# A change to a kernel

A Trainium2 kernel in raw Bass. Each change is traced through the code before it is run; then its result is given, and at the end why.

## The inputs

From the reference program:

~~~python
D_MODEL = 2048
BATCH = 1
SEQ = 256
DEPTH = 1
SSM_WIDTH = D_MODEL // 2
SSM_GROUP = 16
SSM_GROUPS = SSM_WIDTH // SSM_GROUP
SSM_STATE = 64
ATTN_WIDTH = D_MODEL - SSM_WIDTH
HEAD_DIM = 128
N_HEADS = ATTN_WIDTH // HEAD_DIM
DILATED_BRANCHES = ((128, 1), (512, 4), (2048, 16))
FFN_HIDDEN = ((8 * D_MODEL + 3 * 256 - 1) // (3 * 256)) * 256
IN_PROJ_WIDTH = SSM_WIDTH + 3 * ATTN_WIDTH
N_MOD = 6
DT_MIN = 1e-3
DT_MAX = 1e-1
NORM_EPS = 1e-6
MASK_VALUE = -1e30
CHUNK = 64
N_META = 16
D_MIX = D_MODEL
D_POOL = D_MIX // 2
POOL_WINDOWS = (2, 4, 8, 16)
N_POOL_GROUPS = len(POOL_WINDOWS)
POOL_GROUP = D_POOL // N_POOL_GROUPS
D_ATT = D_MIX - D_POOL
N_HEADS_2 = D_ATT // HEAD_DIM
D_IN = D_POOL + 3 * D_ATT + N_HEADS_2
D_FF = ((8 * D_MODEL // 3 + 255) // 256) * 256
Q_BLOCK = 128
EPS = 1e-6
_drawn_inputs = setup_inputs
def setup_inputs(seed=0):
    out = dict(first_inputs(seed))
    for name, value in second_inputs(seed + 1).items():
        if name != "x":
            out[name + "_2"] = value
    return out
def setup_inputs(seed=0):
    import zlib
    import numpy as np
    out = dict(_drawn_inputs(seed))
    spreads = {}
    factors = {'norm1_w': 8.0,
     'ssm_a_re': 64.0,
     'ssm_a_im': 64.0,
     'ssm_log_dt': 64.0,
     'ssm_b_re': 64.0,
     'ssm_b_im': 64.0,
     'ssm_c_re': 64.0,
     'ssm_c_im': 64.0,
     'q_norm_w': 8.0,
     'k_norm_w': 8.0,
     'norm2_w': 8.0,
     'ffn1_norm_2': 11.368,
     'q_norm_2': 128.667,
     'k_norm_2': 101.287,
     'ffn2_norm_2': 10.932,
     'mix_norm_2': 4.001,
     'b_forget_2': 33.024,
     'pool_scale_2': 8.0}
    for name, (base, spread) in spreads.items():
        noise = np.random.default_rng([zlib.crc32(name.encode()), seed]).standard_normal(out[name].shape)
        drawn = base * np.exp(spread * noise) if base else spread * noise
        out[name] = __import__('jax').numpy.asarray(drawn.astype(out[name].dtype))
    for name, factor in factors.items():
        out[name] = (out[name] * factor).astype(out[name].dtype)
    return out
~~~

## The kernel

This version passes the check below. Parts that the changes do not touch are left out, as marked.

~~~python
from contextlib import ExitStack
import numpy as np
import concourse.bass as bass
from concourse import mybir
F32 = mybir.dt.float32
F32R = mybir.dt.float32r
ALU = mybir.AluOpType
ACT = mybir.ActivationFunctionType
AX_X = mybir.AxisListType.X
P = 128
D = 2048
KT = D // P
QUADS = KT // 4
SEQ = 256
META = 16
T = META + SEQ
HALFW = D // 2
HEADS = HALFW // P
FF = 5632
GROUP = 512
CK = 4
# ... lines 22 to 24 left out
SSM_TILES = 64 * STATES // P
STEP = 4
STEPS = SEQ // STEP
P_PHI, P_DEC, P_ZRE, P_ZIM, P_ARE, P_AIM, P_ROWS = 0, 1, 2, 3, 4, 8, 12
EPS = 1e-6
# ... lines 30 to 35 left out
SEQ_COLS = slice(META, T)
V_C, V_N1, V_N2, V_F1, V_MIX, V_F2, V_D, V_PS, V_QK = 0, 16, 32, 48, 64, 80, 96, 104, 112
V_ROWS = 116
SHIFT1, SCALE1, GATE1, SHIFT2, SCALE2, GATE2 = 0, 16, 32, 48, 64, 80
C_IDENT, C_ONES, C_ONEHOT, C_END = 0, 128, 256, 256 + HEADS * HEADS
# ... lines 41 to 45 left out
    sel = np.zeros((HEADS, HEADS, P), np.float32)
    for h in range(HEADS):
        sel[h, h] = 1.0
    dist, mult, mask = [], [], []
# ... lines 50 to 67 left out
        self.name, self.iters, self.groups, self.cpg, self.order = name, iters, groups, cpg, order
        self.body = len(order)
        self.per = {k: order.count(k) for k in "SV"}
        self.n0 = tally["n"]
        self.before = {k: tally[k] for k in "SV"}
# ... lines 73 to 86 left out
    def add(name, iters, groups, cpg, order=None):
# ... lines 88 to 105 left out
def build(nc, a, out):
    phases = plan()
    byname = {p.name: p for p in phases}
    order = {p.name: i for i, p in enumerate(phases)}
    stack = ExitStack()
    with stack:
# ... lines 112 to 115 left out
        def at(name, shape, dt=F32, offset=None):
            n = 4 * int(np.prod(shape[1:]))
            if offset is None:
                offset = cursor[0]
                cursor[0] += (n + 63) // 64 * 64
                assert cursor[0] <= base + slab_bytes, (name, cursor[0] - base, slab_bytes)
            return nc.alloc_sbuf_tensor_at(name, shape, dt, offset=offset)
# ... lines 123 to 126 left out
        res = at("res", [P, KT, T])
        act_at = cursor[0]
        act_hi = at("act_hi", [P, KT, T], F32R)
        act_lo = at("act_lo", [P, KT, T], F32R)
        hid_at = cursor[0]
        hid_hi = at("hid_hi", [P, KT, T], F32R)
        hid_lo = at("hid_lo", [P, KT, T], F32R)
        two_at = cursor[0]
        sig = at("sig", [P, 4, T])
        val = at("val", [P, 4, T])
        proj_at = cursor[0]
        proj = at("proj", [P, 32, T])
        ssq_at = cursor[0]
        ssq = at("ssq", [P, QUADS, T])
        rstd = at("rstd", [P, T])
# ... lines 142 to 144 left out
        mod = at("mod", [P, 96])
        bada = at("bada", [P, 96])
        gain = at("gain", [P, KT])
# ... lines 148 to 150 left out
        hs = at("hs", [P, 5, 32])
        ident = const[:, C_IDENT:C_IDENT + P]
        ones = const[:, C_ONES:C_ONES + P]
        def onehot(h):
            return const[:, C_ONEHOT + HEADS * h:C_ONEHOT + HEADS * (h + 1)]
        xin = at("xin", [P, 2, D], offset=hid_at)
        metain = at("metain", [META, D], offset=hid_at + 16384)
        vin = at("vin", [V_ROWS, P], offset=hid_at + 24576)
        badain = at("badain", [96, P], offset=hid_at + 24576 + 512)
# ... lines 160 to 166 stand in the diff
                "s": [two_at, two_at + 8704], "t": [act_at, act_at + 34816]}
        def over(which, name, shape, dt=F32):
            n = (4 * int(np.prod(shape[1:])) + 63) // 64 * 64
# ... lines 170 to 172 left out
            return at(name, shape, dt, offset=o)
# ... lines 174 to 206 left out
        sel = over("m", "sel", [HEADS, HEADS, P])
# ... lines 208 to 220 left out
        proj_r = at("proj_r", [P, 32, T], F32R, offset=proj_at)
# ... lines 222 to 226 left out
        mult = at("mult", [P, 384], offset=pw_at + 4 * 384 * HEADS)
# ... lines 228 to 234 left out
        ps = stack.enter_context(nc.psum_tensor("ps", [P, 8, 512], F32))
        def sem(name):
            return stack.enter_context(nc.semaphore(name))
        raw_landed = [sem(f"raw_landed{i}") for i in range(RING)]
        hi_ready, lo_ready = sem("hi_ready"), sem("lo_ready")
        chunk_done = sem("chunk_done")
        bank_free = [sem("bank_free_a"), sem("bank_free_b")]
        sig_ready, glu_mul, hid_step, hid_ready = sem("sig_ready"), sem("glu_mul"), sem("hid_step"), sem("hid_ready")
        gate_mul, next_hi_ready = sem("gate_mul"), sem("next_hi_ready")
        act_ready = sem("act_ready")
        sq_ready, ssq_ready, ssq_sum = sem("sq_ready"), sem("ssq_ready"), sem("ssq_sum")
        ms_ready, root_ready, norm_val, norm_bias = sem("ms_ready"), sem("root_ready"), sem("norm_val"), sem("norm_bias")
        dve_link, act_link, pool_link = sem("dve_link"), sem("act_link"), sem("pool_link")
        const_in, vec_in, x_in, mix_in = sem("const_in"), sem("vec_in"), sem("x_in"), sem("mix_in")
        x_t, vec_t, vec_copied, cond_ready, mod_ready = sem("x_t"), sem("vec_t"), sem("vec_copied"), sem("cond_ready"), sem("mod_ready")
        res_in, acc_step, mod_sum, mod_read = (sem(n) for n in ("res_in", "acc_step", "mod_sum", "mod_read"))
        par_t, c_turned, c_ready = (sem(n) for n in ("par_t", "c_turned", "c_ready"))
        e_mul, e_pow, e_slot, c_mul, c_pow, c_slot = (sem(n) for n in ("e_mul", "e_pow", "e_slot", "c_mul", "c_pow", "c_slot"))
# ... lines 253 to 268 stand in the diff
        sel_turned = sem("sel_turned")
        fg_mm, fg_step, cq_t, cq_ready = sem("fg_mm"), sem("fg_step"), sem("cq_t"), sem("cq_ready")
        pooled, pmm, pm_val, pm_hi, pm_free = sem("pooled"), sem("pmm"), sem("pm_val"), sem("pm_hi"), sem("pm_free")
        out_t, out_copied, out_done = sem("out_t"), sem("out_copied"), sem("out_done")
# ... lines 273 to 275 left out
        def w_ada(c, col):
            return ada_rows[:, CK * c:CK * c + CK, bass.ds(col, GROUP)]
        def source(name):
# ... lines 279 to 296 left out
            cpg = byname[name].cpg
            per = byname[name].groups
# ... lines 299 to 308 left out
        def stream(sp, name, head=True, rest=True):
# ... lines 310 to 358 left out
        def gather(pe, acc, bank_, col):
            for m in range(4):
                mm = pe.matmul(ps[:, bank_, col + m:col + m + 1], acc[:, P * m:P * m + P], ones[:, 0:1], start=True, stop=True,
                               skip_group_check=True)
            mm.then_inc(mod_sum, 1)
# ... lines 364 to 413 left out
        def group_done(eng, p, it, g):
            eng.wait_ge(chunk_done, p.before["S"] + it * p.per["S"] + (g + 1) * p.cpg)
        def group_index(p, it, g):
            return 1 + p.g0 // 2 + g // 2 + it * (p.groups // 2)
# ... lines 418 to 425 left out
        def products(pe, name, hi, lo, cols, ready, norm=None, beside=None, within=None):
            p = byname[name]
            n = cols.stop - cols.start
            shared = name == "w_in"
            def body(it, norm=None, within=None):
                for j in range(p.per["S"]):
# ... lines 432 to 435 left out
                    if norm and j == 3:
                        norm_pe(pe, norm, 4)
                    if norm and j == 4:
                        pe.wait_ge(ms_ready, NORMS.index(norm) + 1)
                    if beside:
                        beside(it * p.per["S"] + j)
                    if c == 0:
                        pe.wait_ge(bank_free[half], group_index(p, it, g))
# ... lines 444 to 457 stand in the diff
            for it in range(p.iters if beside else 0):
                body(it)
            loop(pe, 1 if norm or within else p.iters if beside else 0, p.iters, body)
        linked = {"dve": 0, "act": 0, "pool": 0}
        def link(eng, which, ins):
            s = {"dve": dve_link, "act": act_link, "pool": pool_link}[which]
            linked[which] += 1
            ins.then_inc(s, 1)
            eng.wait_ge(s, linked[which])
        NORMS = ["norm1", "norm2", "ffn1_2", "mix_2", "ffn2_2"]
        def norm_pe(pe, name, bank_=0):
            i = NORMS.index(name)
            for g in range(QUADS):
                pe.wait_ge(ssq_ready, QUADS * i + g + 1)
                mm = pe.matmul(ps[:, bank_, 0:T], ones, ssq[:, g, :], start=(g == 0), stop=(g == QUADS - 1))
            mm.then_inc(ssq_sum, 1)
        def root_act(act, name):
            act.wait_ge(ms_ready, NORMS.index(name) + 1)
            act.activation(rstd[:, :], rtmp[:, :], ACT.Sqrt).then_inc(root_ready, 1)
        def norm_act(act, name, shift=None):
# ... lines 478 to 492 stand in the diff
            dve.tensor_scalar(rtmp[:, :], ps[:, bank_, 0:T], 1.0 / D, EPS, ALU.mult, ALU.add).then_inc(ms_ready, 1)
        def root_dve(dve, name):
            i = NORMS.index(name)
# ... lines 496 to 525 stand in the diff
        total = 0
        for nm, k in (("norm1", 4), ("mix1", 2), ("norm2", 4), ("ffn1_2", 4), ("mix_2", 4), ("ffn2_2", 4)):
            ACT0[nm] = total
            total += k
        def squares_act(act, q, count, n):
            act.activation(sig[:, :, :], res[:, 4 * q:4 * q + 4, :] if isinstance(q, int) else
                           res[:, bass.ds(4 * q, 4), :], ACT.Square).then_inc(sq_ready, 1)
        def squares_dve(dve, q, count):
            dve.wait_ge(sq_ready, count + 1)
            o = ssq[:, q, :] if isinstance(q, int) else ssq[:, bass.ds(q, 1), :].rearrange("p a n -> p (a n)")
            dve.tensor_reduce(o, sig[:, :, :].rearrange("p t n -> p n t"), AX_X, ALU.add).then_inc(ssq_ready, 1)
        LATER = {"ffn1_2": V_F1, "mix_2": V_MIX, "ffn2_2": V_F2}
# ... lines 538 to 541 left out
        def next_hi(act, name, q):
            for t in range(4):
                k = 4 * q + t
                ins = act.activation(into(name)[0][:, k, :], res[:, k, :], ACT.Copy, scale=vecs[:, LATER[name] + k:LATER[name] + k + 1])
            ins.then_inc(next_hi_ready, 1)
        def next_lo(dve, name, q):
            dve.wait_ge(next_hi_ready, QUADS * list(LATER).index(name) + q + 1)
            for t in range(4):
                k = 4 * q + t
                ins = dve.scalar_tensor_tensor(out=into(name)[1][:, k, :], in0=res[:, k, :], scalar=vecs[:, LATER[name] + k:LATER[name] + k + 1],
                                               in1=into(name)[0][:, k, :].bitcast(F32), op0=ALU.mult, op1=ALU.subtract)
            ins.then_inc(act_ready, 1)
        def squares_next_act(count, name):
            def sq_act(act, p, it, g):
                squares_of(count)(act, p, it, g)
                next_hi(act, name, g + it * p.groups)
            return sq_act
# ... lines 559 to 567 left out
        def scaled_out(dve, p, it, g):
            group_done(dve, p, it, g)
            cols = slice(0, T)
            dst = proj[:, 4 * g:4 * g + 4, cols] if isinstance(it, int) and it == 0 else \
                proj[:, bass.ds(it * (4 * p.groups) + 4 * g, 4), cols]
            dve.tensor_tensor(dst, bank(g % 2, cols), per_token(cols), ALU.mult).then_inc(bank_free[g % 2], 1)
        def step_cols(t):
            return slice(META + STEPS * t, META + STEPS * t + STEPS)
        def copy_out(act, p, it, g):
# ... lines 577 to 579 left out
            if it == 0:
                for t in range(4):
                    for j in range(STEP):
                        ins = act.activation(proj[32 * j:32 * j + 32, 4 * g:4 * g + 4, step_cols(t)],
# ... lines 584 to 642 left out
        def add_dve(scale):
            def evac(dve, p, it, g):
                cols = ffn_cols(p.name) if p.name.startswith("ffn") else SEQ_COLS
                n = cols.stop - cols.start
                group_done(dve, p, it, g)
                for m in range(4):
                    k = 4 * g + m + it * (4 * p.groups)
                    r = tile_ap(res, k, cols)
                    s = scale[1] if scale[0] == "const" else (
                        mod[:, scale[1] + k:scale[1] + k + 1] if isinstance(k, int) else mod[:, bass.ds(scale[1] + k, 1)])
                    ins = dve.scalar_tensor_tensor(out=r, in0=ps[:, 4 * (g % 2) + m, 0:n], scalar=s, in1=r,
                                                   op0=ALU.mult, op1=ALU.add)
                ins.then_inc(bank_free[g % 2], 1)
            return evac
# ... lines 657 to 691 left out
        def ffn_act(act, f, pending, last, norm=None):
            for i in range(len(PARTS)):
                pending = run_phase(act, f"{f}.up{i}", split_hi, bind(act, gate_act), pending,
                                    ahead={5: lambda: root_act(act, norm)} if norm and i == 0 else None)
                e = last if i == len(PARTS) - 1 else nothing
                pending = run_phase(act, f"{f}.down{i}", split_hi, bind(act, e), pending)
            return pending
        def mean_root(dve, norm):
            return {4: lambda: mean_dve(dve, norm, 4), 5: lambda: root_dve(dve, norm)}
        def ffn_dve(dve, f, pending, evac, last, norm=None):
            for i in range(len(PARTS)):
                up = run_phase(dve, f"{f}.up{i}", split_lo, bind(dve, gate_dve), pending, accg2 if f == "ffn1" and i == 0 else None,
                               norm=i == 0 and not norm, ahead=mean_root(dve, norm) if norm and i == 0 else None)
                def settle(up=up, p=byname[f"{f}.down{i}"]):
                    up()
                    if p.g0:
                        for h in range(2):
                            dve.wait_ge(bank_free[h], p.g0 // 2)
                pending = run_phase(dve, f"{f}.down{i}", split_lo, bind(dve, last if i == len(PARTS) - 1 else evac), settle,
                                    ahead={3: lambda: gate2_dve(dve)} if f == "ffn1" and i == 0 else None)
            return pending
        SSM_IN = 16 * 8
        BLOCKS = SSM_TILES // 4
        BASE = 5
# ... lines 716 to 885 left out
        def e_slots(act, i):
            b = i % 2
            if i >= 2:
                act.wait_ge(k_ps, i - 1)
            for h in range(2):
                for r in range(2):
                    ins = act.activation(e_view(b, h, r)[:, :, 3, h, :], bb[half_rows(h), r, four(i), :], ACT.Copy)
            ins.then_inc(e_slot, 1)
        def c_slots(act, i):
            if i:
                act.wait_ge(y_mm, i)
            for h in range(2):
                for r in range(2):
                    ins = act.activation(c_view(h, r)[:, :, 0, h, :], ctr[half_rows(h), r, four(i), :], ACT.Copy)
# ... lines 900 to 915 left out
        def ssm_act(act, m):
# ... lines 917 to 920 left out
            i, slot = ssm_turn(m, 1)
            if slot == 0 and i < BLOCKS:
# ... lines 923 to 925 left out
                act.activation(bt[:, :, :, :].rearrange("p r t n -> p r (t n)"), ps[:, 5:7, :], ACT.Copy).then_inc(bt_ready, 1)
            if slot == 1:
                if i < BLOCKS:
                    tables(act, i)
                if i:
                    act.wait_ge(k_ps, i)
                    if i >= 2:
                        act.wait_ge(y_mm, i - 1)
                    k_ = ps[0:32, 5, :].rearrange("p (t q) -> p t q", t=4)
# ... lines 935 to 948 stand in the diff
            return x.rearrange("p (o t) n -> p o (t n)", o=1).broadcast_to([P, 2, SEQ])
        def states_in(dve, i):
# ... lines 951 to 953 left out
            if i:
                dve.wait_ge(h_ready, i)
            bu = ps[:, 4, :].rearrange("p (r n) -> p r n", r=2)
            dve.tensor_tensor(flat(t1), bu, both(cs), ALU.mult)
            dve.tensor_tensor(flat(t2), bu[:, ::-1, :], both(sn), ALU.mult).then_inc(rot_step, 1)
            dve.wait_ge(rot_step, 4 * i + 1)
            dve.tensor_tensor(t1[:, 0, :, :], t1[:, 0, :, :], t2[:, 0, :, :], ALU.add)
            dve.tensor_tensor(t1[:, 1, :, :], t1[:, 1, :, :], t2[:, 1, :, :], ALU.subtract).then_inc(rot_step, 1)
            dve.wait_ge(rot_step, 4 * i + 2)
            for r in range(2):
                ins = dve.tensor_tensor_scan(flat(gg)[:, r, :], dec[:, :, :].rearrange("p t n -> p (t n)"), flat(t1)[:, r, :],
# ... lines 965 to 975 left out
        def c_powers(dve, i):
# ... lines 977 to 988 left out
            if i:
                dve.wait_ge(y_mm, i)
            for h in range(2):
                dve.tensor_tensor(c_view(h, 0)[:, :, 1:5, h, :], m0[half_rows(h)], m1[half_rows(h)], ALU.add)
                ins = dve.tensor_tensor(c_view(h, 1)[:, :, 1:5, h, :], m2[half_rows(h)], m3[half_rows(h)], ALU.subtract)
            ins.then_inc(c_pow, 1)
        def ssm_dve(dve, m):
            i, slot = ssm_turn(m, 1)
            if slot == 0 and i:
                states_out(dve, i - 1)
            if slot == 1 and i < BLOCKS:
# ... lines 1000 to 1011 stand in the diff
                    pe.wait_ge(t_ready, i - 1)
                for r in range(2):
# ... lines 1014 to 1016 left out
            if slot == 1:
                if i < BLOCKS:
                    pe.wait_ge(bt_ready, i + 1)
                    pe.wait_ge(bank_free[i // 4], group_index(byname["w_in"], 0, i // 4) + 1)
                    if i:
                        pe.wait_ge(rot_step, 4 * (i - 1) + 1)
# ... lines 1023 to 1027 left out
                if i:
# ... lines 1029 to 1031 left out
                    for t in range(4):
                        for r in range(2):
                            pe.matmul(ps[0:32, 5, P * t:P * t + P], eb[:, b, r, t, 96:P], cp[:, r, t, 0:P], start=(r == 0), stop=False)
# ... lines 1035 to 1048 stand in the diff
                    for t in range(4):
                        o = STEPS * t
                        pe.matmul(ps[:, 7, o:o + STEPS], tt[:, t, :], proj[:, i - 1, step_cols(t)], start=True, stop=False)
# ... lines 1052 to 1096 stand in the diff
            def _(sp):
                sp.dma_start(vin[V_C:V_C + 16, :], a["c"].rearrange("a (t p) -> (a t) p", p=P)).then_inc(vec_in, 16)
                for row, nm in ((V_N1, "norm1_w"), (V_N2, "norm2_w"), (V_F1, "ffn1_norm_2"), (V_MIX, "mix_norm_2"), (V_F2, "ffn2_norm_2")):
                    sp.dma_start(vin[row:row + 16, :], a[nm].rearrange("a (t p) -> (a t) p", p=P)).then_inc(vec_in, 16)
                sp.dma_start(vin[V_D:V_D + 8, :], a["ssm_d"][0].rearrange("(t g) c -> t (g c)", t=8)).then_inc(vec_in, 16)
                sp.dma_start(vin[V_PS:V_PS + 8, :], a["pool_scale_2"].rearrange("a (t p) -> (a t) p", p=P)).then_inc(vec_in, 16)
                for i, nm in enumerate(("q_norm_w", "k_norm_w", "q_norm_2", "k_norm_2")):
                    sp.dma_start(vin[V_QK + i:V_QK + i + 1, :], a[nm]).then_inc(vec_in, 16)
                sp.dma_start(badain[:, :], a["b_ada"].rearrange("a (t p) -> (a t) p", p=P)).then_inc(vec_in, 16)
                stream(sp, "ada1")
                stream(sp, "w_in")
                stream(sp, "glu", rest=False)
                sp.wait_ge(x_in, 32)
            @block.scalar
            def _(act):
# ... lines 1112 to 1139 left out
                for q in range(QUADS):
                    v = (sig, val)[q % 2]
                    if q >= 2:
                        act.wait_ge(ssq_ready, q - 1)
                    act.activation(v[:, :, :], res[:, 4 * q:4 * q + 4, :], ACT.Square).then_inc(sq_ready, 1)
                params_act(act)
                act.wait_ge(mix_in, SSM_IN)
                act.activation(cd[:, :, :, :], c_nat[:, :, :, :].rearrange("p r i (o n) -> p (r i) o n", o=1).broadcast_to([P, 16, 2, STATES]),
                               ACT.Copy).then_inc(pre_act, 1)
                act.wait_ge(c_turned, 1)
                for r in range(2):
                    for h in range(2):
                        src = ps[half_rows(h), 2 * r:2 * r + 2, :].rearrange("p b (i q) -> p (b i) q", q=32)[:, :, 16 * h:16 * h + 16]
                        ins = act.activation(ctr[half_rows(h), r, :, :], src, ACT.Copy, scale=(1.0, -1.0)[r])
                ins.then_inc(c_ready, 1)
                params_turned(act)
                root_act(act, "norm1")
# ... lines 1157 to 1162 stand in the diff
                ssm_pool(pool)
            @block.vector
            def _(dve):
                dve.wait_ge(cond_ready, 1)
                def ada_body(it):
                    for j in range(4):
                        condition(dve, byname["ada1"], it, j, acc_of(acc1, it), j)
# ... lines 1170 to 1185 left out
                dve.tensor_tensor(mod[:, 0:32], ps[:, 5, 0:32], bada[:, 0:32], ALU.add).then_inc(bank_free[1], 1)
                dve.wait_ge(bank_free[1], 1)
                dve.tensor_scalar(gain[:, :], mod[:, 16:32], 1.0, None, ALU.add).then_inc(bank_free[0], 1)
                dve.wait_ge(bank_free[0], 1)
                link(dve, "dve", dve.tensor_tensor(gain[:, :], gain[:, :], vecs[:, V_N1:V_N1 + 16], ALU.mult))
# ... lines 1191 to 1196 stand in the diff
            def _(pe):
                pe.wait_ge(const_in, 16)
                pe.wait_ge(vec_in, 16 * 13)
# ... lines 1200 to 1202 left out
                for q in range(QUADS):
# ... lines 1204 to 1312 left out
        def units_act(act, beside=nothing):
# ... lines 1314 to 1333 left out
        def units_dve(dve, beside=nothing):
            normed_dve(dve, 0)
            for s_ in range(len(UNITS) + 3):
# ... lines 1337 to 1349 left out
                if 1 <= s_ <= len(UNITS):
# ... lines 1351 to 1356 left out
                    link(dve, "dve", dve.scalar_tensor_tensor(out=e, in0=e, scalar=1.0, in1=mult[:, P * qt:P * qt + n], op0=ALU.mult,
                                                              op1=ALU.mult, accum_out=st[:, u, 2:3]))
                    link(dve, "dve", dve.reciprocal(st[:, u, 3:4], st[:, u, 2:3]))
                    dve.tensor_scalar(pn[:, u, 0:n], e, st[:, u, 3:4], None, ALU.mult).then_inc(p_norm, 1)
                if s_ % 2 == 0 and s_ // 2 + 1 < HEADS:
                    normed_dve(dve, s_ // 2 + 1)
                if s_ >= 3:
                    h, qt, n, keys, qs = unit(s_ - 3)
# ... lines 1365 to 1375 stand in the diff
                sp.dma_start(dil[:, 2:HEADS, :], bias[:, 2:HEADS, :]).then_inc(bias_in, 16)
            @block.scalar
            def _(act):
                factors_act(act)
                for h in range(2):
                    act.activation(proj[:, 4 * h:4 * h + 4, SEQ_COLS], proj[:, 4 * h:4 * h + 4, SEQ_COLS],
# ... lines 1382 to 1410 stand in the diff
        SPREAD_AT = {12 * (1 + n // 8) + n % 8: n for n in range(16)}
        SCORE_AT = {14 + i + 4 * (i // 8): i for i in range(16)}
# ... lines 1413 to 1811 left out
        def glu_act(act, p, it, g):
            group_done(act, p, it, g)
            if g:
                act.wait_ge(glu_mul, g)
            act.activation(sig[:, :, 0:SEQ], bank(g, SEQ_COLS), ACT.Sigmoid).then_inc(bank_free[g], 1)
        def glu_dve(dve, p, it, g):
            dve.wait_ge(bank_free[g], group_index(p, it, g) + 1)
# ... lines 1819 to 1829 stand in the diff
                    if f:
                        f()
                fs[-1](*second)
            return run
        block = nc.Block()
        with block:
            @block.sync
            def _(sp):
                stream(sp, "w_out")
                sp.dma_start(wf[:, :, :], a["w_in_2"][0][:, 4 * HALFW:4 * HALFW + HEADS].rearrange("(t p) n -> p t n", p=P)).then_inc(wf_in, 16)
                for f in ("ffn1", "ffn2"):
                    for i in range(len(PARTS)):
                        stream(sp, f"{f}.up{i}")
                        stream(sp, f"{f}.down{i}")
                mix_sp(sp)
                for i in range(len(PARTS)):
                    stream(sp, f"ffn3.up{i}")
                    stream(sp, f"ffn3.down{i}")
                for n in range(8):
                    h, g = divmod(n, 4)
                    sp.wait_ge(out_copied, n + 1)
                    sp.dma_start(out[0, P * h:P * h + P, GROUP * g:GROUP * g + GROUP], outb[:, h, GROUP * g:GROUP * g + GROUP]).then_inc(out_done, 16)
                sp.wait_ge(out_done, 16 * 8)
            @block.scalar
# ... lines 1854 to 1860 stand in the diff
                pend()
                for n in range(8):
                    h, g = divmod(n, 4)
                    act.wait_ge(out_t, n + 1)
# ... lines 1865 to 1876 stand in the diff
                def scale2():
                    dve.wait_ge(mod_sum, 20)
# ... lines 1879 to 1885 stand in the diff
                pend = ffn_dve(dve, "ffn3", pend, add_dve(("const", 0.5)), add_dve(("const", 0.5)), "ffn2_2")
# ... lines 1887 to 1900 stand in the diff
                out_products(pe)
                ffn_pe(pe, "ffn3", ACT0["ffn2_2"], "ffn2_2")
                last = byname["ffn3.down2"]
                for half in range(2):
                    pe.wait_ge(bank_free[half], 1 + last.g1 // 2)
                for n in range(8):
                    h, g = divmod(n, 4)
                    for m in range(4):
                        mm = pe.transpose(ps[:, n, P * m:P * m + P], res[:, 4 * g + m, META + P * h:META + P * h + P], ident)
                    mm.then_inc(out_t, 1)
            @block.gpsimd
            def _(pool):
                mix_pool(pool)
# ... lines 1914 to 1931 left out
~~~

## The check

Each version is built for the chip and then run in the instruction-level simulator with its race detector on. The run must end, and the outputs must be finite and agree with the reference within bounds. A version can fail by a data race, a semaphore race, a deadlock, NaN or inf, wrong values, a read of memory that it has not written, or a refusal by the build. The simulator fills memory that was never written with NaN and refuses most reads of bytes that still belong to an earlier tile.

## Change 1, to the kernel above

~~~diff
--- before.py
+++ after.py
@@ -160,7 +160,6 @@
         outb = at("outb", [P, 2, D], offset=hid_at)
         acc1 = at("acc1", [P, 8, GROUP], offset=proj_at)
         accg1 = at("accg1", [P, 2, GROUP], offset=proj_at + 28 * 4 * T)
-        ynat = at("ynat", [P, 8, T], offset=act_at + 17408)
         accg2 = at("accg2", [P, 4, GROUP], offset=proj_at)
         accb2 = at("accb2", [P, 4, GROUP], offset=proj_at + 9216)
         area = {"h": [hid_at, hid_at + 25600], "x": [hid_at + 25600, two_at], "q": [ssq_at, ssq_at + 6 * 4 * T],
@@ -253,16 +252,17 @@
         bt_ps, bt_ready, k_ps, t_ready, s_ready, y_mm = (sem(n) for n in ("bt_ps", "bt_ready", "k_ps", "t_ready", "s_ready", "y_mm"))
         fr_step, fr_ready, tab_step, tab_ready, dec_ready, dd_ready = (sem(n) for n in (
             "fr_step", "fr_ready", "tab_step", "tab_ready", "dec_ready", "dd_ready"))
-        rot_step, g_ready, h_ready, y_ready, y_nat = (sem(n) for n in ("rot_step", "g_ready", "h_ready", "y_ready", "y_nat"))
+        rot_step, g_ready, h_ready, y_ready = (sem(n) for n in ("rot_step", "g_ready", "h_ready", "y_ready"))
         hs_sq, hs_mm, hs_ms, hs_root, hs_rstd, hs_bc, hs_done = (sem(n) for n in (
             "hs_sq", "hs_mm", "hs_ms", "hs_root", "hs_rstd", "hs_bc", "hs_done"))
-        hs_read, kf_t, kf_copied, bias_in, v_half = (sem(n) for n in ("hs_read", "kf_t", "kf_copied", "bias_in", "v_half"))
+        sel_in, kf_t, kf_copied, bias_in, v_half = (sem(n) for n in ("sel_in", "kf_t", "kf_copied", "bias_in", "v_half"))
         v_t, v_copied = sem("v_t"), sem("v_copied")
         score, logit, negmax, expd, wgt, p_norm, p_t, p_copied, pv, pv_hi, pv_free = (sem(n) for n in (
             "score", "logit", "negmax", "expd", "wgt", "p_norm", "p_t", "p_copied", "pv", "pv_hi", "pv_free"))
         pre_act, pre_pool, par_ready, inverse = sem("pre_act"), sem("pre_pool"), sem("par_ready"), sem("inverse")
         gelu_done, y_split, pool_zero = sem("gelu_done"), sem("y_split"), sem("pool_zero")
         wf_split, wf_in = sem("wf_split"), sem("wf_in")
+        norm_tile, res_tile, sq_tile, sum_tile = (sem(n) for n in ("norm_tile", "res_tile", "sq_tile", "sum_tile"))
         tile_done, tile_free = sem("tile_done"), sem("tile_free")
         heads_squared, heads_summed, heads_read, heads_root, heads_rstd, heads_spread, heads_normed = (sem(n) for n in (
             "heads_squared", "heads_summed", "heads_read", "heads_root", "heads_rstd", "heads_spread", "heads_normed"))
@@ -444,14 +444,17 @@
                     if ready(c) is not None:
                         pe.wait_ge(*ready(c))
                     pe.wait_ge(lo_ready, p.before["S"] + it * p.per["S"] + j + 1)
-                    for t in range(CK):
-                        k = CK * c + t
-                        for m in range(4):
+                    final = name == "w_out" and it == p.iters - 1 and j == p.per["S"] - 1
+                    for t, m in [(t, m) for m in range(4) for t in range(CK)] if final else [(t, m) for t in range(CK) for m in range(4)]:
+                            k = CK * c + t
                             o = out_tile(name, half, m, n)
                             whi, wlo = w_hi[j % 2][:, t, P * m:P * m + P], w_lo[j % 2][:, t, P * m:P * m + P]
-                            pe.matmul(o, whi, hi[:, k, cols], start=(k == 0 and not (shared and m % 2)), stop=False)
-                            pe.matmul(o, whi, lo[:, k, cols], start=False, stop=False)
-                            mm = pe.matmul(o, wlo, hi[:, k, cols], start=False, stop=(k == CK * p.cpg - 1 and not (shared and m % 2 == 0)))
+                            hi_, lo_ = (hi[:, k, cols], lo[:, k, cols]) if not callable(hi) else hi(k)
+                            pe.matmul(o, whi, hi_, start=(k == 0 and not (shared and m % 2)), stop=False)
+                            pe.matmul(o, whi, lo_, start=False, stop=False)
+                            mm = pe.matmul(o, wlo, hi_, start=False, stop=(k == CK * p.cpg - 1 and not (shared and m % 2 == 0)))
+                            if final and t == CK - 1 and m < 3:
+                                mm.then_inc(norm_tile, 1)
                     mm.then_inc(chunk_done, 1)
             if norm or within:
                 body(0, norm, within)
@@ -478,15 +481,10 @@
             i = NORMS.index(name)
             if name != "norm1":
                 root_act(act, name)
-            if shift is not None:
-                n = {"norm1": 0, "norm2": 1}[name]
-                for q in range(QUADS):
-                    v = (val, sig)[q % 2]
-                    act.wait_ge(norm_val, QUADS * i + q + 1)
-                    for t in range(4):
-                        ins = act.activation(v[:, t, :], v[:, t, :], ACT.Identity,
-                                             bias=mod[:, shift + 4 * q + t:shift + 4 * q + t + 1])
-                    ins.then_inc(norm_bias, 1)
+            n = {"norm1": 0, "norm2": 1}[name]
+            for k in range(KT):
+                act.wait_ge(norm_val, KT * n + k + 1)
+                act.activation(act_hi[:, k, :], (val, sig)[k // 4 % 2][:, k % 4, :], ACT.Identity, bias=mod[:, shift + k:shift + k + 1]).then_inc(norm_bias, 1)
         def mean_dve(dve, name, bank_=0):
             i = NORMS.index(name)
             dve.wait_ge(ssq_sum, i + 1)
@@ -496,30 +494,25 @@
             dve.wait_ge(root_ready, i + 1)
             link(dve, "dve", dve.reciprocal(rstd[:, :], rstd[:, :]))
         def norm_dve(dve, name, weight, w0, shift, second):
-            i = NORMS.index(name)
             if name != "norm1":
                 mean_dve(dve, name)
                 root_dve(dve, name)
-            def scaled(q):
+            n = {"norm1": 0, "norm2": 1}[name]
+            for q in range(QUADS):
                 v = (val, sig)[q % 2]
                 if q >= 2:
                     dve.wait_ge(act_ready, ACT0[name] + q - 1)
                 for t in range(4):
                     k = 4 * q + t
-                    ins = dve.scalar_tensor_tensor(out=v[:, t, :], in0=res[:, k, :], scalar=weight[:, w0 + k:w0 + k + 1],
-                                                   in1=rstd[:, :], op0=ALU.mult, op1=ALU.mult)
-                ins.then_inc(norm_val, 1)
-            scaled(0)
-            for q in range(QUADS):
-                if q + 1 < QUADS:
-                    scaled(q + 1)
-                v = (val, sig)[q % 2]
-                s = slice(4 * q, 4 * q + 4)
-                dve.wait_ge(norm_val, QUADS * i + q + 1)
-                if shift is not None:
-                    dve.wait_ge(norm_bias, QUADS * {"norm1": 0, "norm2": 1}[name] + q + 1)
-                link(dve, "dve", dve.tensor_copy(act_hi[:, s, :], v[:, :, :]))
-                dve.tensor_tensor(act_lo[:, s, :], v[:, :, :], act_hi[:, s, :].bitcast(F32), ALU.subtract).then_inc(act_ready, 1)
+                    dve.scalar_tensor_tensor(out=v[:, t, :], in0=res[:, k, :], scalar=weight[:, w0 + k:w0 + k + 1],
+                                             in1=rstd[:, :], op0=ALU.mult, op1=ALU.mult).then_inc(norm_val, 1)
+                for t in range(4):
+                    k = 4 * q + t
+                    dve.wait_ge(norm_val, KT * n + k + 1)
+                    dve.wait_ge(norm_bias, KT * n + k + 1)
+                    ins = dve.scalar_tensor_tensor(out=act_lo[:, k, :], in0=v[:, t, :], scalar=mod[:, shift + k:shift + k + 1],
+                                                   in1=act_hi[:, k, :].bitcast(F32), op0=ALU.add, op1=ALU.subtract)
+                ins.then_inc(act_ready, 1)
                 if q == 0:
                     second()
         ACT0 = {}
@@ -935,14 +928,17 @@
                     for j in range(STEP):
                         ins = act.activation(tt[32 * j:32 * j + 32, :, 32 * j:P], k_[:, :, 0:P - 32 * j], ACT.Copy)
                     ins.then_inc(t_ready, 1)
+                if i + 1 < BLOCKS:
+                    e_slots(act, i + 1)
             if slot == 2:
                 if i:
                     act.wait_ge(y_mm, i)
-                    act.activation(proj[:, i - 1, SEQ_COLS], ps[:, 7, 0:SEQ], ACT.Copy).then_inc(y_ready, 1)
+                    for j in range(STEP):
+                        for t in range(4):
+                            ins = act.activation(proj[32 * t:32 * t + 32, i - 1, META + j:T:STEP], ps[32 * j:32 * j + 32, 7, STEPS * t:STEPS * t + STEPS], ACT.Copy)
+                    ins.then_inc(y_ready, 1)
                 if i < BLOCKS:
                     c_slots(act, i)
-                if i + 1 < BLOCKS:
-                    e_slots(act, i + 1)
         def flat(x):
             return x.rearrange("p r t n -> p r (t n)")
         def both(x):
@@ -1000,12 +996,22 @@
                 states_in(dve, i)
             if slot == 2 and i < BLOCKS:
                 c_powers(dve, i)
+        def small_sums(pe, m, i):
+            if i >= 2:
+                pe.wait_ge(y_ready, i - 1)
+            if m in GATE1_AT:
+                g = GATE1_AT.index(m)
+                pe.wait_ge(acc_step, CK * (byname["w_in"].before["V"] + 4 * g + 4))
+                gather(pe, accg1[:, g % 2, :], 7, SEQ + 4 * g)
+            if m in HEADS_AT:
+                heads_pe(pe, m)
         def ssm_pe(pe, m):
             i, slot = ssm_turn(m, 0)
+            if slot == 0 and i == BLOCKS:
+                small_sums(pe, m, i)
             if slot == 0 and i < BLOCKS:
                 b = i % 2
-                if m - 1 in HEADS_AT:
-                    pe.wait_ge(hs_read, HEADS_AT.index(m - 1) + 1)
+                small_sums(pe, m, i)
                 pe.wait_ge(e_pow, 2 * i + 2)
                 pe.wait_ge(e_slot, i + 1)
                 if i >= 2:
@@ -1035,14 +1041,8 @@
                         mm = pe.matmul(ps[0:32, 5, P * t:P * t + 32], ident[:, 32 * t:32 * t + 32], dd[:, 32 * t:32 * t + 32], start=False, stop=True)
                     mm.then_inc(k_ps, 1)
             if slot == 2:
-                if m in HEADS_AT:
-                    heads_pe(pe, m)
                 if i >= 2:
                     pe.wait_ge(y_ready, i - 1)
-                if m in GATE1_AT:
-                    g = GATE1_AT.index(m)
-                    pe.wait_ge(acc_step, CK * (byname["w_in"].before["V"] + 4 * g + 4))
-                    gather(pe, accg1[:, g % 2, :], 7, SEQ + 4 * g)
                 if i:
                     pe.wait_ge(t_ready, i)
                     pe.wait_ge(h_ready, i)
@@ -1052,45 +1052,38 @@
                         for r in range(2):
                             mm = pe.matmul(ps[:, 7, o + 1:o + STEPS], cp[:, r, t, 32:160], hh[:, r, t, 0:STEPS - 1], start=False, stop=(r == 1))
                     mm.then_inc(y_mm, 1)
-        HEADS_AT = (19, 22, 25, 28)
-        def squares_at(m):
-            return {17: 0, 20: 1, 23: 2, 26: 3}.get(m)
+        HEADS_AT = (17, 20, 23, 26)
         def heads_act(act, m):
-            if m - 1 in HEADS_AT:
-                n = HEADS_AT.index(m - 1)
-                act.wait_ge(hs_mm, n + 1)
-                dst = hs[:, 0, 16 * (n // 2):16 * (n // 2) + 16].rearrange("p (s h) -> p h s", s=2)[:, 4 * (n % 2):4 * (n % 2) + 4, :]
-                act.activation(dst, ps[:, 6, 0:8].rearrange("p (h s) -> p h s", s=2), ACT.Copy).then_inc(hs_read, 1)
-            n = squares_at(m)
+            n = {14: 0, 18: 1, 22: 2, 25: 3}.get(m)
             if n is not None:
                 act.wait_ge(bank_free[n % 2], group_index(byname["w_in"], (n + 2) // 2, n % 2) + 1)
                 if n:
                     act.wait_ge(hs_mm, n)
                 act.activation(proj[:, 24:28, SEQ_COLS], proj[:, 8 + 4 * n:12 + 4 * n, SEQ_COLS], ACT.Square).then_inc(hs_sq, 1)
-            if m == 30:
+            if m == 32:
                 act.wait_ge(hs_ms, 1)
                 act.activation(hs[:, 2, :], hs[:, 1, :], ACT.Sqrt).then_inc(hs_root, 1)
         def heads_pe(pe, m):
             n = HEADS_AT.index(m)
             pe.wait_ge(hs_sq, n + 1)
-            pe.wait_ge(bt_ready, (m - BASE) // 3 + 1)
             for e in range(4):
                 for s_ in range(2):
-                    mm = pe.matmul(ps[:, 6, 2 * e + s_:2 * e + s_ + 1], proj[:, 24 + e, META + P * s_:META + P * s_ + P], ones[:, 0:1],
+                    c = SEQ + 32 + 16 * (n // 2) + 8 * s_ + 4 * (n % 2) + e
+                    mm = pe.matmul(ps[:, 7, c:c + 1], proj[:, 24 + e, META + P * s_:META + P * s_ + P], ones[:, 0:1],
                                    start=True, stop=True, skip_group_check=True)
             mm.then_inc(hs_mm, 1)
         def heads_dve(dve, m):
-            if m == 30:
-                dve.wait_ge(hs_read, 4)
-                dve.tensor_scalar(hs[:, 1, :], hs[:, 0, :], 1.0 / P, EPS, ALU.mult, ALU.add).then_inc(hs_ms, 1)
-            if m == 31:
+            if m == 32:
+                dve.wait_ge(hs_mm, 4)
+                dve.wait_ge(y_mm, BLOCKS)
+                dve.tensor_scalar(hs[:, 1, :], ps[:, 7, SEQ + 32:SEQ + 64], 1.0 / P, EPS, ALU.mult, ALU.add).then_inc(hs_ms, 1)
                 dve.wait_ge(hs_root, 1)
                 link(dve, "dve", dve.reciprocal(hs[:, 2, :], hs[:, 2, :]))
                 link(dve, "dve", dve.tensor_tensor(hs[:, 3, :], hs[:, 2, :], hs[:, 2, :], ALU.mult))
                 link(dve, "dve", dve.tensor_tensor(hs[:, 3, :], hs[:, 3, :], hs[:, 1, :], ALU.mult))
                 link(dve, "dve", dve.tensor_scalar(hs[:, 3, :], hs[:, 3, :], -0.5, 1.5, ALU.mult, ALU.add))
                 dve.tensor_tensor(hs[:, 4, :], hs[:, 2, :], hs[:, 3, :], ALU.mult).then_inc(hs_rstd, 1)
-        GATE1_AT = (7, 10, 13, 16, 22, 25, 28)
+        GATE1_AT = (5, 8, 14, 17, 20, 26, 29)
         block = nc.Block()
         with block:
             @block.sync
@@ -1157,6 +1150,7 @@
                 flush = run_phase(act, "w_in", split_hi, bind(act, copy_out), lambda: norm_act(act, "norm1", 0), peel=4,
                                   beside=lambda m: (ssm_act(act, m), heads_act(act, m)))
                 ssm_act(act, 32)
+                heads_act(act, 32)
                 flush()
             @block.gpsimd
             def _(pool):
@@ -1191,6 +1185,7 @@
                 run_phase(dve, "w_in", split_lo, nothing, lambda second: norm_dve(dve, "norm1", gain, 0, 0, second), gate1_acc(dve), norm=True,
                           peel=4, beside=lambda m: (ssm_dve(dve, m), heads_dve(dve, m)))
                 ssm_dve(dve, 32)
+                heads_dve(dve, 32)
                 dve.wait_ge(mod_sum, 16)
                 dve.tensor_tensor(mod[:, GATE1:GATE1 + 32], ps[:, 7, SEQ:SEQ + 32], bada[:, GATE1:GATE1 + 32], ALU.add)
             @block.tensor
@@ -1365,11 +1360,21 @@
                     dve.wait_ge(pv_hi, s_ - 2)
                     dve.tensor_tensor(act_lo[:, 8 + h, qs], ps[:, 6 + (s_ - 3) % 2, 0:P], act_hi[:, 8 + h, qs].bitcast(F32),
                                       ALU.subtract).then_inc(pv_free, 1)
+        def y_halves(dve, s_):
+            if s_ == 11:
+                dve.wait_ge(gelu_done, 2)
+            if s_ in (11, 13):
+                s = slice(2 * (s_ - 11), 2 * (s_ - 11) + 4)
+                dve.tensor_copy(act_hi[:, s, SEQ_COLS], proj[:, s, SEQ_COLS]).then_inc(y_split, 1)
+            if s_ in (12, 14):
+                s = slice(2 * (s_ - 12), 2 * (s_ - 12) + 4)
+                dve.wait_ge(y_split, s_ - 11)
+                dve.tensor_tensor(act_lo[:, s, SEQ_COLS], proj[:, s, SEQ_COLS], act_hi[:, s, SEQ_COLS].bitcast(F32), ALU.subtract).then_inc(y_split, 1)
         block = nc.Block()
         with block:
             @block.sync
             def _(sp):
-                sp.dma_start(sel[:, :, :], a["sel"].rearrange("a (h p) -> a h p", h=HEADS)).then_inc(mix_in, 16)
+                sp.dma_start(sel[:, :, :], a["sel"].rearrange("a (h p) -> a h p", h=HEADS)).then_inc(sel_in, 16)
                 bias = a["dilated"].rearrange("p (h n) -> p h n", h=HEADS)
                 sp.dma_start(dil[:, 0:2, :], bias[:, 0:2, :]).then_inc(mix_in, 16)
                 sp.dma_start(mult[:, :], a["mult"]).then_inc(mix_in, 16)
@@ -1382,29 +1387,21 @@
                                    ACT.Gelu_apprx_tanh).then_inc(gelu_done, 1)
                 v_act(act)
                 units_act(act)
-            @block.gpsimd
-            def _(pool):
-                pool.wait_ge(gelu_done, 2)
-                for j in range(STEP):
-                    for t in range(4):
-                        ins = pool.tensor_scalar(ynat[32 * t:32 * t + 32, :, META + j:T:STEP], proj[32 * j:32 * j + 32, 0:8, step_cols(t)], 1.0, None, ALU.mult)
-                ins.then_inc(y_nat, 1)
             @block.vector
             def _(dve):
                 v_dve(dve)
-                dve.wait_ge(mix_in, SSM_IN + 48)
-                units_dve(dve)
+                dve.wait_ge(mix_in, SSM_IN + 32)
+                units_dve(dve, lambda s_: y_halves(dve, s_))
             @block.tensor
             def _(pe):
                 factors_pe(pe)
                 v_pe(pe, (0, 1))
-                pe.wait_ge(mix_in, SSM_IN + 48)
+                pe.wait_ge(sel_in, 16)
                 pe.wait_ge(kf_copied, 1)
                 spread_pe(pe, 0)
                 v_pe(pe, (2, 3))
                 units_pe(pe)
-        y_lo = hid_hi[:, 8:16, :]
-        MIX2 = SSM_IN + 16 * 7
+        MIX2 = SSM_IN + 16 * 6
         MIX_TILES = (8, 16, 24, 12, 20, 28, 4, 0)
         OUT_K = (2, 1, 3, 0)
         SUM_AT = {6: 0, 10: 1, 18: 2, 22: 3}
@@ -1819,11 +1816,39 @@
             s_ = slice(4 * g, 4 * g + 4)
             if g:
                 dve.wait_ge(act_ready, ACT0["mix1"] + g)
-            dve.tensor_tensor(val[:, :, 0:SEQ], sig[:, :, 0:SEQ], ynat[:, s_, SEQ_COLS], ALU.mult).then_inc(glu_mul, 1)
+            dve.tensor_tensor(val[:, :, 0:SEQ], sig[:, :, 0:SEQ], proj[:, s_, SEQ_COLS], ALU.mult).then_inc(glu_mul, 1)
             dve.wait_ge(glu_mul, g + 1)
-            link(dve, "dve", dve.tensor_copy(act_hi[:, s_, SEQ_COLS], val[:, :, 0:SEQ]))
-            dve.tensor_tensor(act_lo[:, s_, SEQ_COLS], val[:, :, 0:SEQ], act_hi[:, s_, SEQ_COLS].bitcast(F32),
-                              ALU.subtract).then_inc(act_ready, 1)
+            hi = proj_r[:, 24 + 4 * g:28 + 4 * g, SEQ_COLS]
+            link(dve, "dve", dve.tensor_copy(hi, val[:, :, 0:SEQ]))
+            dve.tensor_tensor(proj_r[:, s_, SEQ_COLS], val[:, :, 0:SEQ], hi.bitcast(F32), ALU.subtract).then_inc(act_ready, 1)
+        def scale2_pe(pe, m):
+            p = byname["w_out"]
+            if m == 14:
+                pe.wait_ge(bank_free[0], group_index(p, 1, 0) + 1)
+            for g in {14: (0, 1, 2), 15: (3,)}.get(m, ()):
+                pe.wait_ge(acc_step, CK * (p.before["V"] + 4 * g + 4))
+                gather(pe, accb2[:, g, :], 1, 4 * g)
+        def last_add(dve):
+            p = byname["w_out"]
+            for m in range(4):
+                k = 12 + m
+                if m < 3:
+                    dve.wait_ge(norm_tile, m + 1)
+                else:
+                    group_done(dve, p, 1, 1)
+                r = res[:, k, SEQ_COLS]
+                dve.scalar_tensor_tensor(out=r, in0=ps[:, 4 + m, 0:SEQ], scalar=mod[:, GATE1 + k:GATE1 + k + 1], in1=r,
+                                         op0=ALU.mult, op1=ALU.add).then_inc(res_tile if m < 3 else bank_free[1], 1)
+        def last_squares(act):
+            p = byname["w_out"]
+            act.wait_ge(ssq_ready, 2 * QUADS - 1)
+            for m in range(4):
+                act.wait_ge(*((res_tile, m + 1) if m < 3 else (bank_free[1], group_index(p, 1, 1) + 1)))
+                act.activation(sig[:, m, :], res[:, 12 + m, :], ACT.Square).then_inc(sq_tile if m < 3 else sq_ready, 1)
+        def first_mixed(k):
+            if k < 8:
+                return proj_r[:, 24 + k, SEQ_COLS], proj_r[:, k, SEQ_COLS]
+            return act_hi[:, k, SEQ_COLS], act_lo[:, k, SEQ_COLS]
         def then(*fs):
             def run(*second):
                 for f in fs[:-1]:
@@ -1854,7 +1879,7 @@
             def _(act):
                 pend = run_phase(act, "glu", split_hi, bind(act, glu_act), None)
                 pend = run_phase(act, "w_out", split_hi, bind(act, squares_of(4)), pend)
-                pend = ffn_act(act, "ffn1", then(pend, lambda: norm_act(act, "norm2", 48)), squares_next_act(8, "ffn1_2"))
+                pend = ffn_act(act, "ffn1", then(lambda: last_squares(act), lambda: norm_act(act, "norm2", 48)), squares_next_act(8, "ffn1_2"))
                 pend = ffn_act(act, "ffn2", pend, squares_next_act(12, "mix_2"), "ffn1_2")
                 pend = mix_act_all(act, pend)
                 pend = ffn_act(act, "ffn3", pend, nothing, "ffn2_2")
@@ -1865,12 +1890,6 @@
                     act.activation(outb[:, h, GROUP * g:GROUP * g + GROUP], ps[:, n, :], ACT.Copy).then_inc(out_copied, 1)
             @block.vector
             def _(dve):
-                dve.wait_ge(y_nat, 1)
-                for g in range(2):
-                    hi, lo = slice(4 * g, 4 * g + 4), slice(8 + 4 * g, 12 + 4 * g)
-                    link(dve, "dve", dve.tensor_copy(hid_hi[:, hi, SEQ_COLS], ynat[:, hi, SEQ_COLS]))
-                    dve.tensor_tensor(hid_hi[:, lo, SEQ_COLS], ynat[:, hi, SEQ_COLS], hid_hi[:, hi, SEQ_COLS].bitcast(F32),
-                                      ALU.subtract).then_inc(y_split, 1)
                 pend = run_phase(dve, "glu", split_lo, bind(dve, glu_dve), None)
                 gate1 = with_squares(4, add_dve(("mod", 32)))
                 pend = run_phase(dve, "w_out", split_lo, bind(dve, gate1), pend, accb2)
@@ -1879,7 +1898,7 @@
                     link(dve, "dve", dve.tensor_tensor(gain[:, :], ps[:, 1, 0:16], bada[:, SCALE2:SCALE2 + 16], ALU.add))
                     link(dve, "dve", dve.tensor_scalar(gain[:, :], gain[:, :], 1.0, None, ALU.add))
                     link(dve, "dve", dve.tensor_tensor(gain[:, :], gain[:, :], vecs[:, V_N2:V_N2 + 16], ALU.mult))
-                pend = ffn_dve(dve, "ffn1", then(pend, scale2, lambda second: norm_dve(dve, "norm2", gain, 0, 48, second)), add_dve(("mod", 80)),
+                pend = ffn_dve(dve, "ffn1", then(scale2, lambda: last_add(dve), lambda second: norm_dve(dve, "norm2", gain, 0, 48, second)), add_dve(("mod", 80)),
                                squares_next_dve(8, "ffn1_2", add_dve(("mod", 80))))
                 pend = ffn_dve(dve, "ffn2", pend, add_dve(("const", 0.5)), squares_next_dve(12, "mix_2", add_dve(("const", 0.5))), "ffn1_2")
                 pend = mix_dve_all(dve, pend)
@@ -1887,14 +1906,15 @@
                 pend()
             @block.tensor
             def _(pe):
-                products(pe, "glu", hid_hi, y_lo, SEQ_COLS, lambda c: (y_split, c + 1))
-                products(pe, "w_out", act_hi, act_lo, SEQ_COLS, lambda c: (act_ready, ACT0["mix1"] + c + 1) if c < 2 else None)
-                p = byname["w_out"]
-                pe.wait_ge(bank_free[0], group_index(p, 1, 0) + 1)
-                for g in range(4):
-                    pe.wait_ge(acc_step, CK * (p.before["V"] + 4 * g + 4))
-                    gather(pe, accb2[:, g, :], 1, 4 * g)
-                norm_pe(pe, "norm2")
+                products(pe, "glu", act_hi, act_lo, SEQ_COLS, lambda c: (y_split, 2 * c + 2))
+                products(pe, "w_out", first_mixed, None, SEQ_COLS, lambda c: (act_ready, ACT0["mix1"] + c + 1) if c < 2 else None,
+                         beside=lambda m: scale2_pe(pe, m))
+                for g in range(QUADS - 1):
+                    pe.wait_ge(ssq_ready, QUADS + g + 1)
+                    pe.matmul(ps[:, 0, 0:T], ones, ssq[:, g, :], start=(g == 0), stop=False)
+                for m in range(4):
+                    pe.wait_ge(*((sq_tile, m + 1) if m < 3 else (sq_ready, 2 * QUADS)))
+                    pe.matmul(ps[:, 0, 0:T], ones, sig[:, m, :], start=False, stop=(m == 3)).then_inc(*((ssq_ready, 1) if m == 2 else (ssq_sum, 1) if m == 3 else (sum_tile, 1)))
                 ffn_pe(pe, "ffn1", ACT0["norm2"])
                 ffn_pe(pe, "ffn2", ACT0["ffn1_2"], "ffn1_2")
                 mix_products(pe)
~~~

### Trace

1. Hunks in order.
- `ynat` is removed; `y_nat` and `hs_read` go; `sel_in`, `norm_tile`, `res_tile`, `sq_tile`, `sum_tile` are new.
- `products`: the last `w_out` chunk runs m-major and raises `norm_tile`; `hi` may be a callable.
- `norm_act`/`norm_dve`: ScalarE writes `act_hi` tile by tile; `norm_val` and `norm_bias` count to 16 per norm.
- `ssm_act`: `e_slots` moves to slot 1; the y copy becomes 16 transposing block copies from bank 7 into `proj`.
- `small_sums`: gate gathers and head sums move to slot 0, bank 7; `HEADS_AT`, `GATE1_AT` and the square times change; `heads_dve` reads bank 7 at m = 32.
- `y_halves` splits y into `act_hi/lo[:, 0:8]`; the GpSimd block goes; the `mix_in` counts drop by 16.
- `glu_dve` writes `proj_r`; `scale2_pe`, `last_add`, `last_squares` and `first_mixed` are new; the norm2 sum is written inline.

2. The norm split. VectorE raises `norm_val` once per tile k; ScalarE waits `norm_val >= KT*n+k+1`, writes `act_hi[:, k]` and raises `norm_bias`; VectorE waits for both before `act_lo`. norm1 runs 1..16, norm2 17..32. Reuse of `val` at q = 2 waits `act_ready >= ACT0+1`, which follows `norm_bias` 4, so ScalarE's reads are finished. In norm2 `sig` is rewritten at q = 1, after `mean_dve` has waited `ssq_sum` 2, which the last matmul on `sig[:, 3]` raises. The float32r output on ScalarE has the form of `next_hi`, whose target `into` is left out. No fault.

3. Slot numbers. From the old `(m - BASE) // 3` with `BASE = 5`, TensorE has block i, slot s at m = 5 + 3i + s. ScalarE and VectorE use `ssm_turn(m, 1)`, which the old copy at `m - 1 in HEADS_AT` and `ssm_act(act, 32)` place one step later (6 + 24 + 2 = 32). `ssm_turn` is left out. `HEADS_AT` 17, 20, 23, 26 are slot 0 of i = 4..7; `GATE1_AT` 5, 8, 14, 17, 20, 26, 29 are slot 0 of i = 0, 1, 3, 4, 5, 7, 8, the last served by the `i == BLOCKS` branch. All are reached.

4. Bank 7 against the y copy. The copy of y(i−1) is ScalarE slot 2 of i, after `y_mm >= i`, and raises `y_ready` to i. `small_sums` at slot 0 of i waits `y_ready >= i-1`, the copy from ScalarE slot 2 of i−1, which is the latest one that can run, since `y_mm` i comes later on TensorE. For i = 8, m = 29, the wait is `y_ready >= 7`. Matmuls complete in program order per the Trainium skill (TensorE: Matmul & The Clock Gate), so copy i follows these sums. The `start=True` sums clear bits only between y groups, each of which opens and closes in slot 2. Columns: y 0..255, gates 260 and up to 283, heads 288..319, disjoint.

5. Does moving the gather earlier deadlock? At m = 5, g = 0, TensorE waits `acc_step` for four V chunks; VectorE's order of V chunks in `w_in` and `gate1_acc` are left out. `accg1[:, g % 2]` reuse is guarded there too, unseen. For the heads: ScalarE at m = 14 waits `bank_free[0]` for group (it 1, g 0). With 32 chunks, 4 iterations and 8 chunks each, that group covers chunks 8..11 and is copied out by about 13; n = 1 covers 12..15 (square at 18), n = 2 16..19 (22), n = 3 20..23 (25). TensorE needs them at 17, 20, 23, 26, each after the square; ScalarE's `hs_mm >= n` at 18, 22, 25 is met by TensorE at 17, 20, 23. No cycle in the printed lines. `proj[:, 24:28]` is also the target of it 3, g 0 (chunks 24..27), copied after chunk 27, hence after the sums at 26.

6. `heads_dve` at m = 32 reads `ps[:, 7, 288:320]` after `hs_mm >= 4` and `y_mm >= 8`. ScalarE's `ssm_act(act, 32)` is slot 2 of i = 8: it waits `y_mm >= 8` and reads `ps[..., 7, 0:256]` in 16 copies. Both engines are released by the same count, and VectorE does not wait `y_ready` 8 in the printed lines. The Trainium skill (PSUM — Partial Sum Buffer) states that ScalarE read against VectorE read on one bank and quadrant collides even on disjoint columns. Is anything between? VectorE's `ssm_dve(dve, 32)` is slot 2 with i = 8 and does nothing. The passing version's read of `ps[:, 7, SEQ:SEQ+32]` after `ssm_dve(dve, 32)` was likewise unordered with the last y copy, so the check has accepted an unordered read pair on this bank; both accesses are reads. The suspicion stays small but is not closed by a line.

7. The transposing y copy. It reads `ps[32j.., 7, 64t..]` and writes `proj[32t.., i-1, META+j:T:4]`, matching the removed GpSimd mapping; start partitions are multiples of 32. `proj[:, i-1]` held u, last read by the matmul ahead of `y_mm` i. Each of the 16 destinations is disjoint.

8. `e_slots(act, i+1)` in slot 1 waits `k_ps >= i`, raised by TensorE slot 1 of i, one step earlier; the same wait already stands above it. It closes.

9. `y_halves`. s = 11 writes tiles 0..3 (`y_split` 1); s = 12 waits 1, gives 2; s = 13 gives 3 on tiles 4..7; s = 14 waits 3, gives 4. `glu` waits 2c+2 = 2 and 4. The `t` area begins at `act_at`, so attention scratch may overlay `act_hi[:, 0:8]`; those allocations and the `beside` call are left out. The removed `ynat` sat on `act_lo[:, 0:8]` in this same block, which shows that half free.

10. `glu_dve`. `proj_r[:, 24:32]` overlays v, finished with the earlier block; `accb2` spans bytes 9216..17408 of `proj`, tiles 8..15, clear of 0..7 (8704 bytes) and 24..31. The low half overwrites `proj[:, s_]` after `glu_mul >= g+1`. `first_mixed` reads hi at 24+k and lo at k, as written. `act_hi[:, 0:8]` stays intact for the second `glu` group.

11. The `w_out` tail. Chunk 15 is it 1, g 1, banks 4..7. `norm_tile` m+1 marks bank 4+m complete while TensorE writes a later bank. `scale2_pe` at 14 writes bank 1 after group (1, 0) is evacuated; `scale2` waits `mod_sum` 20 and reads bank 1 only. `last_squares` waits `ssq_ready >= 7` before reusing `sig`. `ssq_ready` reaches 8 from the m = 2 matmul, which follows the wait on 7; `sq_ready` 8 comes from m = 3; `bank_free[1]` gets its increment from `last_add`. Later counts are preserved: the next `squares_of(8)` is far after `ssq_sum` 2. All four squares cover columns 0..T of tiles 12..15, so the sum has 16 tiles.

12. `mix_in`: the wait `SSM_IN + 32` is the full count of two DMAs, `sel` has `sel_in`, `MIX2` drops by 16. Consistent.

13. Weighing. No certain fault appears in the printed lines. The open risks are the two reads of bank 7 in step 6, the unseen V order in step 5 and the `t` area in step 9. The riskiest new write, `small_sums` into bank 7, is closed by `pe.wait_ge(y_ready, i - 1)`. The version should pass, with a data race the likeliest alternative.

Verdict before the run: it passes the check (chance of passing: 62 in 100).

### Result

The version failed with a data race.

~~~text
PsumBankConflict: PSUM bank conflict (core 0): Activation READ(ps) and the earlier DVE READ(ps) both use PSUM bank 7, partitions 0-31, and nothing orders them: the earlier instruction is DVE instruction #474 and engine Activation is only synchronized with DVE instructions through #464.
Prior Instruction I-2256 : DVE TensorScalarPtr wait:S[y_mm]>=8 out=[dt.float32@hs_76_set+32:[[160, 128], [1, 32]]] in=[dt.float32@ps_set+3872:[[4096, 128], [1, 32]], 0.0078125, 0.000001] op0=AluOpType.mult reverse0=False op1=AluOpType.add reverse1=False apply_transpose=False is_tensor_scalar_addr=False is_scalar_tensor_tensor=False is_tensor_tensor_scan=False negate_second_output=False  update:S[hs_ms]++1
Current Instruction I-1007 : ACT Activation wait:S[y_mm]>=8 out=[dt.float32@proj_64_set+1920:[[8704, 32], [4, 64]]] in=[dt.float32@ps_set+3584:[[4096, 32], [1, 64]], 0, 1, 0] func=ActivationFunctionType.Copy 
~~~

## Trying a fix

Step 6 found it. DVE instruction #474 is `heads_dve` reading bank 7, columns 288 to 319; the Activation READ is the last y copy; both wait `y_mm>=8`. `heads_dve` must also wait for that copy's `y_ready` 8, which `ssm_act(act, 32)` raises before `heads_act` waits `hs_ms`.

~~~diff
--- before.py
+++ after.py
@@ -1077,4 +1077,5 @@
                 dve.wait_ge(hs_mm, 4)
                 dve.wait_ge(y_mm, BLOCKS)
+                dve.wait_ge(y_ready, BLOCKS)
                 dve.tensor_scalar(hs[:, 1, :], ps[:, 7, SEQ + 32:SEQ + 64], 1.0 / P, EPS, ALU.mult, ALU.add).then_inc(hs_ms, 1)
                 dve.wait_ge(hs_root, 1)
~~~

`y_ready` rises once for each i from 1 to 8, on the last of the 16 copies, so 8 places all ScalarE reads of bank 7 before the VectorE read. The later `mod[:, GATE1:GATE1 + 32]` read follows on VectorE. No cycle arises, because the copies need only `y_mm`. The remaining risk is a fault hidden until now: the `t` area under `y_halves`, or the new `w_out` tail with its left-out helpers. Chance of passing: 77 in 100.

The patched version failed with a data race.

~~~text
PsumBankConflict: PSUM bank conflict (core 0): PE WRITE(ps) and the earlier DVE READ(ps) both use PSUM bank 7, partitions 0-31, and nothing orders them: the earlier instruction is DVE instruction #474 and engine PE is only synchronized with DVE instructions through #473. Two engines may not access one 2048-byte PSUM bank within the same 32-partition quadrant at the same time, reads included and whether or not their bytes overlap (here partitions 0-127 on DVE and 0-127 on PE): the bank is one single-ported RAM per partition and the hardware does not arbitrate. On trn2 the NEFF runs to completion and NRT reports TRAINIUM_NC_ERROR_TYPE_PSUM_COLLISION (NRT_EXEC_COMPLETED_WITH_ERR, code 1004), a colliding read can return corrupted data and a colliding Activation or DVE write is mostly dropped; measured for every pairing of a PE write, an Activation read or write and a DVE read or write in one block, clean across quadrants and across banks. Order the two with a semaphore wait, or put them on different banks. (neuron-cc's scheduler fences such pairs, in a pass concourse does not run; Tile s
~~~

### A second try, on top of the first

The first fault is gone, and the second READ/WRITE pair that it hid now shows. DVE instruction #474 is still the `heads_dve` read of bank 7; now a PE WRITE is unordered after it, PE knowing DVE only through #473. The message is cut before its instruction lines. Columns 256 to 287 need eight gathers, but `GATE1_AT` lists seven, so the write is likely the eighth, in left-out lines after `w_in`. Neither `y_mm` 8, `hs_mm` 4 nor `y_ready` 8 covers it. Change 1 set this off by making `heads_dve` read bank 7, ahead of the wait for `mod_sum` 16. The read must follow that wait, which already guards the gate read of the same bank. Moving the call below it adds no wait.

~~~diff
--- before.py
+++ after.py
@@ -1187,6 +1187,6 @@
                           peel=4, beside=lambda m: (ssm_dve(dve, m), heads_dve(dve, m)))
                 ssm_dve(dve, 32)
+                dve.wait_ge(mod_sum, 16)
                 heads_dve(dve, 32)
-                dve.wait_ge(mod_sum, 16)
                 dve.tensor_tensor(mod[:, GATE1:GATE1 + 32], ps[:, 7, SEQ:SEQ + 32], bada[:, GATE1:GATE1 + 32], ALU.add)
             @block.tensor
~~~

The count 16 includes the last gather, and matmuls complete in order, so no TensorE write of this block to bank 7 should remain. A cycle would need that gather to wait for something behind `hs_ms`, such as the final `flush`. The message speaks against it: TensorE was synchronized only through #473, while #474 raises `hs_ms`. The `y_ready` wait stays for the copies. Later blocks may still hide a fault, chiefly the `w_out` tail. Chance of passing: 77 in 100.

The patched version passed the check.

The pass confirms that the `y_ready` wait and the read after `mod_sum` 16 together leave no reported conflict. That the write was the eighth gather remains a guess at left-out lines, and the patched version was not run on a chip. The patch cures the fault by ordering. The write could instead wait for `hs_ms`, in left-out lines.

## Why change 1 failed

The deciding rule is in the second message and in the Trainium skill (PSUM — Partial Sum Buffer): two engines may not use one bank and quadrant at once, reads included, even on disjoint columns. On a chip an overlap would give status 1004, and the reads could return wrong values (not run).

Before the change, ScalarE copied the head sums from bank 6 and `heads_dve` read SBUF after `hs_read` 4. VectorE's printed bank 7 read stood behind `mod_sum` 16. A read moved to bank 7 must also be ordered against TensorE's later writes there, whatever columns they use.

The trace in hindsight. Step 6 found the ScalarE and VectorE pair and cited the right rule. It then dismissed it: "so the check has accepted an unordered read pair on this bank; both accesses are reads." It took the passing kernel's `ps[:, 7, SEQ:SEQ + 32]` read to be unordered with the last y copy. That read stands behind `dve.wait_ge(mod_sum, 16)`, and the TensorE lines that bring the count to 16 are not all printed, so the comparison settled nothing. It also treated read against read as mild, against the rule quoted in the same step.

Step 6 did not ask which TensorE writes to bank 7 could still follow. `GATE1_AT` holds seven gathers of four columns, 28 of the 32 read, which was a printed sign that something was left to write. The second run showed a TensorE write unordered with the `heads_dve` read.

Step 13 listed the pair as open with no closing line, then forecast a pass. Its opening claim, that no certain fault appears in the printed lines, was false, and an unclosed bank conflict should have decided the forecast. The other open risks (steps 5 and 9) lie in lines that the patched version keeps. Step 4 also miscounted: the gate sums begin at column `SEQ + 4 * g` = 256 for g = 0, not 260; the column ranges are still disjoint.

To carry over. When a change moves a PSUM read to another engine or bank, list every other engine's access to that bank in the same 32-partition quadrants and the same window, reads and later writes included. Two engines released by the same semaphore count are not ordered with each other by that count, and disjoint columns of one bank and quadrant do not help.
